# Hybrid trunk forward pass: HGRN recurrence, biased causal attention, feed-forward, RMS normalization

A Trainium2 kernel in Tile, and a series of changes to it. Each change is traced through the code, then its result is given.

Weights stream from HBM on the sync queue into six `raw` slots (two more are cut from `bt` after attention), and ScalarE and VectorE split them into high and low float32r parts whose products TensorE sums in PSUM. The Python class `Order` keeps one list of waiting operations per engine, records readers and writers on each `Buf`, and emits an operation when its dependencies have ended and its slots are free. `Ring` and `alias` let several tags share slots through one common `past` list. `attend` runs once for each of eight heads: scores, relative bias from `bt`, softmax with its maximum subtracted, transposition of the probabilities, and the product with the values. Up to the last feed-forward, residual sums stay feature-major in `hT`, and `Stats` accumulates the squares for each normalization but the final one.

## The inputs

The reference program's inputs, by name, type and shape:

~~~text
x: float32 [1, 256, 1024]
norm_mix: float32 [2, 1024]
norm_ffn: float32 [2, 1024]
hgrn_w_in: float32 [1, 1024, 4096]
hgrn_lb_logits: float32 [2, 1024]
hgrn_out_norm: float32 [1, 1024]
hgrn_w_out: float32 [1, 1024, 1024]
moba_w_in: float32 [1, 1024, 3072]
moba_w_out: float32 [1, 1024, 1024]
rel_bias_table: float32 [32, 8]
ffn_w13: float32 [2, 1024, 5632]
ffn_w2: float32 [2, 2816, 1024]
final_norm: float32 [1024]
~~~

## The kernel

This version passes the check below. Parts that the changes do not touch are left out, as marked.

~~~python
from contextlib import ExitStack
import concourse.bass as bass
import concourse.tile as tile
from concourse import mybir
from concourse._compat import with_exitstack
from concourse.masks import make_identity
FT = mybir.dt.float32
FR = mybir.dt.float32r
I32 = mybir.dt.int32
U8 = mybir.dt.uint8
U16 = mybir.dt.uint16
AF = mybir.ActivationFunctionType
OP = mybir.AluOpType
P = 128
S = 256
D = 1024
DFF = 2816
NH = 8
KT = D // P
FTN = DFF // P
EPS = 1e-6
SCALE = float(P) ** -0.5
MASKED = -1.0e30
MAGIC = 0x5F3759DF
CHUNK = 1024
SUB = 1024
FIRST = (512, 512, 512, 512)
PARTS = {0: 2, 4: 2, 5: 2}
LEVELS = (2, 4, 8, 16)
JOINT = {4: 20, 8: 24, 16: 32, 32: 48, 64: 0}
SHIFTS = (("k1", 0), ("q2", 0), ("k2", 0), ("q16", 0), ("k16", 0), ("q8", 8), ("k8", 8), ("q4", 12), ("k4", 12),
          ("q64", 16), ("k64", 32), ("q32", 48), ("k32", 48))
EVEN = slice(56, 56 + P)
NOH = 640
REP = 16
BUCKET_STARTS = tuple(range(17)) + (21, 27, 35, 46, 59, 77, 99, 128, 166, 216)
def quad(layer, k):
    return [("ffn_w2", layer, k + a, 512 * b, 512) for a, b in ((0, 1), (1, 0), (1, 1), (0, 0))]
def weight_plan():
    plan = []
    def token_major(name, c0):
        for k in range(KT - 2):
            for nh in range(2):
                plan.append((name, 0, k, c0 + 512 * nh, 512))
        for nh in range(2):
            for k in (KT - 2, KT - 1):
                plan.append((name, 0, k, c0 + 512 * nh, 512))
    def column(name, layer, c0, ks=range(KT)):
        for k in ks:
            plan.append((name, layer, k, c0, P))
    def rows(name, layer, k):
        for j in range(KT):
            plan.append((name, layer, k, P * j, P))
    def last_rows(name, layer, nk):
        for j in range(KT):
            column(name, layer, P * j, (nk - 2, nk - 1))
    def all_rows(name):
        for k in range(KT - 2):
            rows(name, 0, k)
        last_rows(name, 0, KT)
# ... lines 61 to 76 left out
    token_major("hgrn_w_in", 2 * D)
    for h in range(NH):
        column("hgrn_w_in", 0, D + P * h)
        column("hgrn_w_in", 0, P * h)
# ... lines 81 to 83 left out
    token_major("moba_w_in", 2 * D)
    for h in range(NH):
        column("moba_w_in", 0, P * h)
        column("moba_w_in", 0, D + P * h)
# ... lines 88 to 90 left out
NCOLS = sum(p[4] for p in weight_plan())
NCHUNK = NCOLS // CHUNK
assert NCHUNK * CHUNK == NCOLS
class Buf:
    def __init__(self, ring):
        self.ring, self.tile, self.readers, self.writers, self.held = ring, None, [], [], False
    def __getitem__(self, i):
        return self.tile[i]
class Ring:
    def __init__(self, make, bufs):
        self.make, self.bufs, self.past = make, bufs, []
    def new(self, held=False):
        b = Buf(self)
        b.held = held
        return b
class Slots:
    def __init__(self, tiles):
        self.slots = [[t, None, True] for t in tiles]
    def new(self, held=False):
        b = Buf(self)
        b.held = held
        return b
    def first(self, order):
        best = None
        for s in self.slots:
            t = None if not s[2] else 0.0 if s[1] is None else order.done(s[1])
            if t is not None and (best is None or t < best[0]):
                best = t, s
        return best
    def take(self, b, order):
        s = self.first(order)[1]
        b.tile, s[1] = s[0], b
class Op:
    __slots__ = ("eng", "cost", "fn", "deps", "alloc", "due", "seq", "end", "nbytes", "early", "after")
class Order:
    LAT = 130.0
    WINDOW = 450.0
    EARLY = 1500.0
    def __init__(self):
        self.clock = {"V": 0.0, "A": 0.0, "G": 0.0, "S": 0.0}
        self.now = 0.0
        self.tile = 0.0
        self.dma = 0.0
        self.wait = {"V": [], "A": [], "G": [], "S": [], "T": []}
        self.seq = 0
    def op(self, eng, cost, fn, reads=(), writes=(), alloc=(), due=0.0, nbytes=0, early=None):
        o = Op()
        o.early = self.EARLY if early is None else early
        o.after = None
        o.eng, o.cost, o.fn, o.alloc, o.nbytes = eng, cost, fn, tuple(alloc), nbytes
        o.due, o.end, o.seq = self.tile + due, None, self.seq
        self.seq += 1
        deps = []
        for b in reads:
            deps += b.writers
        for b in writes:
            deps += b.readers
        o.deps = [d for d in dict.fromkeys(deps)]
        for b in reads:
            b.readers.append(o)
        for b in tuple(writes) + o.alloc:
            b.writers.append(o)
        self.wait[eng].append(o)
        return o
    def free_at(self, ring):
        if isinstance(ring, Slots):
            got = ring.first(self)
            return None if got is None else got[0]
        if len(ring.past) < ring.bufs:
            return 0.0
        return self.done(ring.past[-ring.bufs])
    def done(self, b):
# ... lines 163 to 165 left out
        for u in b.readers + b.writers:
            if u.end is None:
                return None
            t = max(t, u.end)
        return t
    def ready(self, o):
        if o.after is not None and o.after.end is None:
            return None
        t = 0.0
        for d in o.deps:
            if d.end is None:
                return None
            t = max(t, d.end)
        for b in o.alloc:
            f = self.free_at(b.ring)
# ... lines 181 to 184 left out
    def emit(self, o, t):
# ... lines 186 to 194 left out
        o.end = end
        self.wait[o.eng].remove(o)
        for b in o.alloc:
            if isinstance(b.ring, Slots):
# ... lines 199 to 202 left out
        o.fn()
    def pick(self, eng, limit):
        best = None
        for o in self.wait[eng]:
            if best is not None and (o.due, o.seq) > (best[0].due, best[0].seq):
                continue
# ... lines 209 to 227 left out
    def need(self, cond):
        for _ in range(20000):
# ... lines 230 to 238 left out
            for eng in self.clock:
                self.clock[eng] = max(self.clock[eng], self.now - 500.0)
        raise RuntimeError([(o.eng, o.due, o.fn) for w in self.wait.values() for o in w][:20])
    def written(self, *bufs):
        def cond():
# ... lines 244 to 252 left out
        self.need(cond)
    def main(self, cost, tiles=0.0):
        self.now += cost
        self.tile += tiles
    def flush(self):
        while any(self.wait.values()):
            self.pump()
            self.now += 25.0
def cv(n, fast=False):
    return ((n / 2 if fast else n) + 66) / 0.96
def ca(n, ptr=0):
    return n / 1.2 + 93 + 93 * ptr
def cg(n):
    return 150 + 2.1 * n
def ct(n):
    return 4 * max(n, P) / 2.4 + 3
MM = 109.2
@with_exitstack
def hybrid_trunk(ctx: ExitStack, tc: tile.TileContext, wts, xT, par, gfin, tab, masks, out):
    nc = tc.nc
    V, A, G, T = nc.vector, nc.scalar, nc.gpsimd, nc.tensor
    ctx.enter_context(tc.manual_schedule())
    sb = ctx.enter_context(tc.tile_pool(name="sb", bufs=1))
    ps = ctx.enter_context(tc.tile_pool(name="ps", bufs=4, space=bass.MemoryType.PSUM))
    dr = ctx.enter_context(tc.tile_pool(name="dr", bufs=1, space=bass.MemoryType.DRAM))
    od = Order()
    rings = {}
    def cut(b, off, *dims):
        t = b.tile if hasattr(b, "ring") else b
        return bass.AP(tensor=t.tensor, offset=t.offset + off, ap=[list(t.ap[0])] + [list(d) for d in dims])
    def ring(tag, shape, bufs, dt=FT):
        if tag not in rings:
            rings[tag] = Ring(lambda: sb.tile(shape, dt, name=tag, tag=tag, bufs=bufs), bufs)
        return rings[tag]
    def new(tag, shape, bufs=1, dt=FT, held=False):
        return ring(tag, shape, bufs, dt).new(held)
    def alias(tag, other, shape, dt=FT):
        o = rings[other]
        rings[tag] = Ring(lambda: sb.tile(shape, dt, name=tag, tag=other, bufs=o.bufs), o.bufs)
        rings[tag].past = o.past
    def inside(tag, c0, n, bufs, b, shift=0):
        turn = [0]
        def make():
            turn[0] += 1
            c = c0 + shift + n * ((turn[0] - 1) % bufs)
            return b.tile[:, c:c + n]
        rings[tag] = Ring(make, bufs)
        return c0 + n * bufs
    def lay_out():
        lead = sb.tile([P, 96], FT, name="lead")
        for t in ("whi", "wlo"):
            ring(t, [P, SUB], NSUB, FR).make()
        sb.tile([P, 48], FT, name="gap")
# ... lines 306 to 309 left out
        b.tile = sb.tile([P, 14 * 2 * S], FT, name="qk", tag="qk", bufs=1)
# ... lines 311 to 314 left out
    def fixed(tag, shape, dt=FT):
        b = new(tag, shape, 1, dt)
        b.tile = b.ring.make()
        return b
    for g in "AB":
        rings["ps" + g] = Ring(lambda g=g: ps.tile([P, 512], FT, name="ps" + g, tag=g, bufs=4), 4)
    def bank(g, held=False):
        return rings["ps" + g].new(held)
    def main_bank(g):
        b = bank(g, held=True)
        r = b.ring
        od.need(lambda: od.free_at(r))
        b.tile = r.make()
        r.past.append(b)
        return b
    class Mark:
        def __init__(self, end):
            self.end = end
    def wrote(b):
        b.writers = [Mark(od.now)]
    plan = weight_plan()
    RAW, NSUB = 6, 6
    lead = lay_out()
    rings["raw"] = Slots([sb.tile([P, SUB], FT, name=f"raw{i}") for i in range(RAW)])
    wsum = sb.tile([P, SUB], FT, name="wsum")
# ... lines 340 to 351 left out
    def add_sub(kind, si, o, n, tiles):
        nonlocal at
        subs.append((kind, si, o, n, at))
        at += tiles
# ... lines 356 to 373 left out
    def make_subs(upto):
        while ws["made"] < min(upto, len(subs)):
# ... lines 376 to 387 left out
            if i == 0:
                def begin(h=h, r=src, n=n):
                    V.tensor_copy(h[:, :n // 2], r[:, :n // 2])
                    A.activation(h[:, n // 2:n], r[:, n // 2:n], AF.Copy)
                    for fn in behind_first:
                        fn()
                ws["A"] = od.op("V", cv(n, True), begin, reads=[src], alloc=[h], due=due - 10)
                each = 2
            else:
                each = 1
                oa = od.op("A", ca(n), lambda h=h, r=src, o=o, n=n: A.activation(h[:, :n], r[:, o:o + n], AF.Copy),
                      reads=[src], alloc=[h], due=due)
            def low(h=h, lo=lo, r=src, o=o, m=n // each, each=each):
                for c in range(0, m * each, m):
                    V.tensor_tensor(lo[:, c:c + m], r[:, o + c:o + c + m], h[:, c:c + m].bitcast(FT), op=OP.subtract)
# ... lines 403 to 415 left out
        def start():
            n = m // parts
            for o in range(0, m, n):
                nc.sync.dma_start(r[:, o:o + n], wts[c0 // CHUNK, :, c0 % CHUNK + o:c0 % CHUNK + o + n])
# ... lines 420 to 443 left out
        def __init__(self, i, c, n):
            self.i, self.c, self.n = i, c, n
        @property
        def hi(self):
            od.written(hi_b[self.i])
            return hi_b[self.i][:, self.c:self.c + self.n]
        @property
        def lo(self):
            od.written(lo_b[self.i])
            return lo_b[self.i][:, self.c:self.c + self.n]
    keep = {"from": None}
    def piece(name, layer, k, c0, n):
        assert plan[ws["piece"]] == (name, layer, k, c0, n), (plan[ws["piece"]], (name, layer, k, c0, n))
        ws["piece"] += 1
        return sub_piece("", n)
# ... lines 459 to 469 left out
    def free_subs(upto):
        for j in range(max(0, upto - 12), upto):
            if hi_b[j].held:
                hi_b[j].held = lo_b[j].held = False
                hi_b[j].readers.append(Mark(od.now))
                lo_b[j].readers.append(Mark(od.now))
    def mm(o, a, b, start=False, stop=False):
        T.matmul(o, a, b, start=start, stop=stop, skip_group_check=True)
    class X:
        def __init__(self, tag, k, bufs=2):
            self.h = new(f"{tag}h{k}", [P, S], bufs, FR, held=True)
            self.l = new(f"{tag}l{k}", [P, S], bufs, FR, held=True)
        @property
        def hi(self):
            od.written(self.h)
            return self.h.tile
        @property
        def lo(self):
            od.written(self.l)
            return self.l.tile
        def free(self):
            for b in (self.h, self.l):
                b.held = False
                b.readers.append(Mark(od.now))
    def mm_w(o, w, x, start=False, stop=False):
# ... lines 495 to 500 left out
        od.pump()
    def mm_x(o, x, w, tt, start=False, stop=False, cost=2 * MM, tiles=2.0):
        c = slice(tt * P, tt * P + P)
        mm(o, x.hi[:, c], w.hi, start=start)
# ... lines 505 to 511 left out
    warm = sb.tile([P, 1], FT, name="warm")
    ones128 = sb.tile([P, P], FT, name="ones128")
# ... lines 514 to 516 left out
    mhalf = sb.tile([P, 2], FT, name="mhalf")
    V.memset(mhalf, -0.5)
    ident = sb.tile([P, P], FT, name="ident")
# ... lines 520 to 527 left out
    class Issued:
        def __init__(self, si):
            self.si = si
        @property
        def end(self):
            o = loads.get(self.si)
            return None if o is None or o.end is None else 0.0
    def parameters():
        A.dma_start(pv.tile, par)
        A.activation(warm, warm, AF.Copy)
    od.op("S", 60, parameters, writes=[pv], nbytes=32768, due=-100)
    ahead = sb.tile([P, 4, 1], FT, name="ahead")
    od.op("S", 60, lambda: A.dma_start(ahead, wts[1:5, :, 0:1].rearrange("c p x -> p c x")), nbytes=2048, due=-99)
    hT = sb.tile([P, KT, S], FT, name="hT")
# ... lines 542 to 548 left out
    NMK = 2 * P + 64 * 2 * len(LEVELS)
# ... lines 550 to 562 left out
    sb.tile([P, 8], FT, name="gap3")
# ... lines 564 to 566 left out
    def split_x(x, k, g, due):
        hi, lo, h = x[k].h, x[k].l, hb[k]
        od.op("A", ca(S, 1), lambda: A.activation(hi.tile, hT[:, k, :], AF.Copy, scale=gain(g)[:, k:k + 1]),
              reads=[h, pv], alloc=[hi], due=due)
        low = lambda: V.scalar_tensor_tensor(lo.tile, hT[:, k, :], gain(g)[:, k:k + 1], hi.tile.bitcast(FT),
                                             op0=OP.mult, op1=OP.subtract)
        od.op("V", 396, (lambda: behind_first.append(low)) if g == k == 0 else low, reads=[h, pv, hi], alloc=[lo],
              due=due + .1)
    class Stats:
        def __init__(self):
            self.acc = None
        def add(self, fn, n, bs, due):
            if self.acc is None:
                self.acc = a = new("sqacc", [P, 512], 2)
                od.op("A", ca(n), lambda: A.activation(a[:, :n], fn(), AF.Square), reads=bs, alloc=[a], due=due)
            else:
                a = self.acc
                s = new("sq", [P, 512], 2)
                od.op("A", ca(n), lambda: A.activation(s[:, :n], fn(), AF.Square), reads=bs, alloc=[s], due=due)
                od.op("V", cv(n), lambda: V.tensor_tensor(a[:, :n], a[:, :n], s[:, :n], op=OP.add),
                      reads=[s, a], writes=[a], due=due)
        def add_half(self, i, fn, bs, due):
            c = slice(i % 2 * S, i % 2 * S + S)
            if i % 2 == 0:
# ... lines 591 to 600 left out
        def finish(self, g, due, pow_cost=500, settle=None, place=None):
            a = self.acc
            b = bank(g)
            od.op("V", cv(S), lambda: V.tensor_tensor(a[:, :S], a[:, :S], a[:, S:], op=OP.add), reads=[a], writes=[a],
                  due=due)
            def sums():
                for tt in range(2):
                    mm(b[:, tt:tt + 1], a[:, tt * P:tt * P + P], ones, start=(tt == 0), stop=True)
            od.op("T", 430, sums, reads=[a], alloc=[b], due=due, early=700.0)
            v = new("nv", [P, 2], 2)
            od.op("V", 80, lambda: V.tensor_scalar(v.tile, b[:, :2], 1.0 / D, EPS, op0=OP.mult, op1=OP.add),
                  reads=[b], alloc=[v], due=due - 40)
            self.col = y = new("ny", [P, 2], 4)
            od.op("G", pow_cost, lambda: G.tensor_tensor(y.tile, v.tile, mhalf, op=OP.pow), reads=[v], alloc=[y], due=due)
            c = bank(g)
            def spread():
                for tt in range(2):
                    T.transpose(c[:, tt * P:tt * P + P], y[:, tt:tt + 1].to_broadcast([P, P]), ident)
                if settle:
                    x = settle().h.tile
                    mm(c[:, S:S + 2], x[:, :P], x[:, :2], start=True, stop=True)
            o = od.op("T", 220, spread, reads=[y], alloc=[c], due=due, early=700.0)
            if place:
                o.deps.append(place)
            self.row = r = new("rrow", [P, S], 2)
            od.op("A", ca(S), lambda: A.activation(r.tile, c[:, :S], AF.Copy), reads=[c], alloc=[r], due=due - 40)
    def residual(i, b, x, g, stats, row, due):
        h2 = hT[:, 2 * i:2 * i + 2, :]
        flat = lambda: b[:, :].rearrange("p (j t) -> p j t", j=2)
        if row is not None:
            t = new("yt", [P, 2, S], 2)
            od.op("V", cv(512), lambda: V.tensor_tensor(t.tile, flat(), row.tile.unsqueeze(1).to_broadcast([P, 2, S]),
                                                        op=OP.mult), reads=[b, row], alloc=[t], due=due)
            od.op("V", cv(512), lambda: V.tensor_tensor(h2, t.tile, h2, op=OP.add), reads=[t], writes=hb[2 * i:2 * i + 2], due=due)
        else:
            od.op("V", cv(512), lambda: V.tensor_tensor(h2, flat(), h2, op=OP.add), reads=[b], writes=hb[2 * i:2 * i + 2], due=due)
        for k in (2 * i, 2 * i + 1):
            split_x(x, k, g, due)
        stats.add(lambda: h2.rearrange("p j t -> p (j t)"), 512, hb[2 * i:2 * i + 2], due + 8)
    def out_rows(name, layer, k, us, banks, nk, done, begin=None):
        if k == nk - 2:
            return
        ks = (k - 1, k) if k == nk - 1 else (k,)
        for j in range(KT):
            b, s = banks[j // 2], (j % 2) * S
            for kk in ks:
                mm_w(b[:, s:s + S], piece(name, layer, kk, P * j, P), us[kk] if j or not begin else begin,
                     start=(kk == 0 and j % 2 == 0),
                     stop=(kk == nk - 1))
            if k == nk - 1 and j % 2:
                wrote(b)
                done(j // 2)
                b.held = False
        for kk in ks:
            us[kk].free()
    def token_major(name, c0, x, g, evac, late, order=(("hi", "hi"), ("lo", "hi"), ("hi", "lo"))):
        banks = [[main_bank(g) for _ in range(2)] for _ in range(2)]
        for k in range(KT - 2):
            for nh in range(2):
                steps = [[(of, part, tt, 0, 512)] for of, part in order for tt in range(2)]
                if not ws["piece"]:
# ... lines 662 to 665 left out
                w = piece(name, 0, k, c0 + 512 * nh, 512)
                if k < late:
                    for step in steps:
                        for of, part, tt, o, n in step:
                            mm(banks[nh][tt][:, o:o + n], getattr(x[k], of)[:, tt * P:tt * P + P],
                               getattr(w, part)[:, o:o + n], start=(k == o == 0 and (of, part) == ("hi", "hi")))
                        od.main(2 * MM, 2 / 3)
# ... lines 673 to 676 left out
        for nh in range(2):
            keep["from"] = ws["sub"]
            w = [piece(name, 0, k, c0 + 512 * nh, 512) for k in (KT - 2, KT - 1)]
            for tt in range(2):
                b = banks[nh][tt]
                for n, k in enumerate((KT - 2, KT - 1)):
                    mm_x(b[:, :], x[k], w[n], tt, stop=(n == 1))
                wrote(b)
# ... lines 685 to 688 left out
    def feature_major(name, layer, c0, x, g):
        b = main_bank(g)
        for k in range(KT):
            mm_w(b[:, :S], piece(name, layer, k, c0, P), x[k], start=(k == 0), stop=(k == KT - 1))
        wrote(b)
        b.held = False
        return b
# ... lines 696 to 731 left out
    def evac_i(nh, tt, b):
        od.op("A", ca(512, 1), lambda: A.activation(ii[:, tt, 512 * nh:512 * nh + 512], b[:, :], AF.Copy,
                                                    scale=st0.col[:, tt:tt + 1]),
              reads=[b, st0.col], writes=[ii], due=4)
# ... lines 736 to 750 left out
    class Core:
# ... lines 752 to 776 left out
                def prod(a=a, t=t):
                    v = a.tile.rearrange("p (b z) -> p b z", z=2)
                    G.tensor_tensor(t.tile, v[:, :, 0], v[:, :, 1], op=OP.mult)
# ... lines 780 to 797 left out
        def gate(self, b):
            so = self.so
            b, src = normed(self.h, b, 12)
            od.op("A", ca(S), lambda: A.activation(so.tile, src(), AF.Sigmoid), reads=[b], alloc=[so], due=12)
        def step(self, m, due):
            Q, K, tot = self.Q, self.K, self.tot[m]
            if m < 64:
# ... lines 805 to 846 left out
            def last():
                A.activation(q[:, :64], Q[:, P:192], AF.Copy, scale=tot[:, 3:4])
                A.activation(q[:, 64:], Q[:, 192:], AF.Copy)
                A.activation(k[:, :64], k[:, :64], AF.Copy, scale=tot[:, 1:2])
            od.op("A", 3 * ca(64) + 186, last, reads=[Q, k, tot], writes=[k], alloc=[q], due=due)
        def scores(self, due):
            h, Q, K, mov = self.h, self.Q, self.K, self.mov
            pm = pms[h % 2]
            moff = {m: 2 * P + P * i for i, m in enumerate(LEVELS)}
            def take(m, src):
                d = ((2 * m, 64 // m), (1, m))
                V.copy_predicated(cut(pm, m, (S - m, 2), *d), cut(mk, moff[m], (64, 2), (m, 64 // m), (1, m)), src)
            def level(b, c, m):
                mm(b[:, c:c + P], joint(K[m], m), second(Q[m], m), start=True, stop=True)
            b0 = bank("A")
            ev = self.even
            def s0():
                for a, (c, to) in enumerate(((64, 64), (S, 192))):
                    mm(b0[:, to:to + P].rearrange("p (y x) -> p y x", y=2), K[2][:, a * P:a * P + P],
                       cut(mov, c, (P, 2), (1, 64)), start=True, stop=True)
            od.op("T", 2 * ct(P), s0, reads=[K[2], mov], alloc=[b0], due=due)
            def s0e():
                v = b0[:, :384].rearrange("p (a y x) -> p a y x", a=2, y=3)[:, :, 0:3:2]
                V.copy_predicated(pm[:, 0:3:2].rearrange("p a (x z) -> p a z x", z=2),
                                  mk[:, :2 * P].rearrange("p (a z x) -> p a z x", a=2, z=2), v)
# ... lines 872 to 892 left out
            def far():
                for r, n, a, t, c in ((0, 32, 0, 32, 0), (64, 32, 0, 96, 32), (32, 32, 2, 0, 64), (96, 32, 2, 64, 96),
                                      (0, 64, 0, 64, P), (64, 64, 2, 0, 192)):
                    A.activation(pm[r:r + n, a, t:t + n], b3[r:r + n, c:c + n], AF.Copy)
                A.activation(pm[:, 1, :], b3[:, 2 * P:3 * P], AF.Copy)
# ... lines 898 to 900 left out
            def values():
                mm(b4[:, :S], ii[:, 0, hs], pm[:, 0:2, :].rearrange("p a t -> p (a t)"), start=True)
                mm(b4[:, P:S], ii[:, 1, hs], pm[:, 2, :], stop=True)
# ... lines 904 to 917 left out
    for i, (tag, n, pad) in enumerate((("sgf", S, 16), ("ff", S, 48), ("mov", 512, 56))):
        sb.tile([P, pad], FT, name=f"gap{i}")
# ... lines 920 to 940 left out
    class Again:
        @property
        def tile(self):
            if not hasattr(self, "made"):
                self.made = sb.tile([P, NOH], FR, name="again", tag="be", bufs=1)
            return self.made
    def again(tag, past):
        b = Again()
        for i, part in enumerate("hl"):
            inside(f"d{part}{tag}", 32 + S * i, S, 1, b)
            rings[f"d{part}{tag}"].past += past
    def copied(tag, x):
        y = X("d", tag, 1)
        for a, b in ((x.h, y.h), (x.l, y.l)):
            od.op("G", cg(S), lambda a=a, b=b: G.tensor_copy(b.tile, a.tile), reads=[a], alloc=[b], due=20)
        return y
    def spread_table():
        G.memset(e[:, S:511], MASKED)
        G.tensor_copy(cut(e, 511, (1, REP)), tb[:, :REP])
        G.tensor_copy(cut(e, 255, (-1, REP)), tb[:, :REP])
        for b in range(REP, len(BUCKET_STARTS)):
            lo = BUCKET_STARTS[b]
            ends = [min(x, (*BUCKET_STARTS, S)[b + 1]) for x in (S, P + 1)]
            if ends[0] == ends[1]:
                n = ends[0] - lo
                G.tensor_copy(cut(e, 256 - lo - n, (255 + 2 * lo + n, 2), (1, n)), cut(tb, b, (0, 2), (0, n)))
                continue
            for n, at in ((ends[0] - lo, 256 - ends[0]), (ends[1] - lo, 511 + lo)):
                if n > 0:
                    G.tensor_copy(cut(e, at, (1, n)), cut(tb, b, (0, n)))
    od.op("G", 3000, spread_table, reads=[tb], writes=[e], due=0)
    again("u", [])
    twin = copied("u", us[KT // 2])
    class Hidden:
        @property
        def tile(self):
            if not hasattr(self, "made"):
                self.made = sb.tile([P, 14 * 2 * S], FR, name="hx", tag="qk", bufs=1)
            return self.made
    hx, at = Hidden(), 0
    for n in range(7):
        for part in "hl":
            at = inside(f"h{part}{n}", at, S, 2, hx)
            rings[f"h{part}{n}"].past += [old, old]
    alias("lg", "mov", [P, 512])
    alias("pt", "sq", [P, 512])
    x1 = {k: X("x", k) for k in range(KT)}
    st1 = Stats()
    banks = [main_bank("B") for _ in range(4)]
    for k in range(KT):
        out_rows("hgrn_w_out", 0, k, us, banks, KT, lambda i: residual(i, banks[i], x1, 2, st1, sto.row, 4 * i),
                 twin if k == KT // 2 else None)
    twin.free()
    class Place:
        end = None
    place = Place()
    st1.finish("B", 30, place=place)
    scr = dr.tile([P, NOH], FT, name="scr")
    scr_b = Buf(None)
    rings["be"] = Ring(None, 1)
    flat = Ring(lambda t=sb.tile([P, 2 * S], U16, name="flat"): t, 1)
    turns = [sb.tile([P, 2 * S], U16, name=f"turns{i}") for i in range(2)]
    rings["turns"] = Ring(lambda: turns[len(rings["turns"].past) % 2], 2)
    sb.tile([P, P], FT, name="rest")
    od.op("G", 1000, lambda: G.dma_start(scr, e.tile), reads=[e], writes=[scr_b], nbytes=4 * P * NOH, due=80)
    heads3 = lambda r, n, j: bt[r:r + n, :].rearrange("p (h j s) -> p h j s", h=NH, j=3)[:, :, j]
    rows = lambda off, step, n: bass.AP(tensor=scr.tensor, offset=scr.offset + off, ap=[[step, n], [REP * NOH, NH], [1, P]])
    c = 0
    for i, p in enumerate(plan):
        if p[0] == "ffn_w13":
            break
        c += p[4]
    at = [si for si, (c0, _) in enumerate(segs) if c0 >= c][0]
    TABLES = (18, 20, 21, 22, 23) + 8 * (71,) + 5 * (72,)
    tables = [(r, 64, 1, rows(r, 1, 64)) for r in range(0, P, 64)]
    tables += [(r, REP, j, rows(off - r, NOH - 1, REP)) for r in range(0, P, REP) for j, off in ((0, 255), (2, 511))]
    for i, (r, n, j, src) in enumerate(tables):
        od.op("S", 60, lambda r=r, n=n, j=j, src=src: nc.sync.dma_start(heads3(r, n, j), src), reads=[scr_b], writes=[bt],
              nbytes=4096 * n, due=0).deps.append(Issued(at + TABLES[i]))
    def first_four(layer, bk, x, hidden):
        for k in range(KT - 2):
            w = {}
            keep["from"] = ws["sub"]
            for j in range(4):
                for half in range(2):
                    w[j, half] = piece("ffn_w13", layer, k, half * DFF + P * j, P)
                    o = bk[j][:, half * S:half * S + S]
                    mm(o, w[j, half].hi, x[k].hi, start=(k == 0 and half == 0))
                    od.main(MM)
                    mm(o, w[j, half].lo, x[k].hi)
                    od.main(MM, .67)
                    place.end = 0.0 if (j, half) == (3, 0) else None
                    od.pump()
            for j in range(4):
                for half in range(2):
                    mm(bk[j][:, half * S:half * S + S], w[j, half].hi, x[k].lo)
                    od.main(MM, .33)
                od.pump()
            keep["from"] = None
            free_subs(ws["sub"])
        for j in range(4):
            for half in range(2):
                for k in (KT - 2, KT - 1):
                    mm_w(bk[j][:, half * S:half * S + S], piece("ffn_w13", layer, k, half * DFF + P * j, P), x[k],
                         stop=(k == KT - 1))
            wrote(bk[j])
            hidden(j, bk[j])
            bk[j].held = False
    rings["be"].past.append(twin.l)
    again("x", [])
    def gate_up(layer, j, b, x, begin):
        for half in range(2):
            for k in range(KT):
                mm_w(b[:, half * S:half * S + S], piece("ffn_w13", layer, k, half * DFF + P * j, P), x[k] if k or half else begin,
                     start=(k == 0 and half == 0), stop=(k == KT - 1))
        wrote(b)
    alias("uu", "mov", [P, 512])
    alias("gu", "sqacc", [P, 512])
    alias("wdiff", "yt", [P, 512])
    alias("yq", "yt", [P, 512])
    QUADS = (FTN - 4) // 2
    class Strassen:
# ... lines 1063 to 1097 left out
        def wait_fold(self, nh, tt):
            for i in (2, 3):
                if self.final[nh, tt] is self.m[i]:
                    od.need(lambda: self.read[i][0].end)
        def hidden(self, j, b, copied):
# ... lines 1103 to 1125 left out
            self.split(self.hs[j], u, lambda: u.tile, S, due + 4)
        def split(self, x, b, src, n, due):
            hi, lo = x.h, x.l
            r = (lambda t: t) if n != "z" else lambda t: t.rearrange("p (z t) -> p z t", z=2)
# ... lines 1130 to 1164 left out
        def fold(self, i, *to):
            m, col = self.m[i], self.stats.col
            for tt, nh, plus in to:
# ... lines 1168 to 1171 left out
                self.filled.add((tt, nh))
                def add(c=c, at=at, tt=tt, first=first):
                    if first:
                        V.tensor_scalar(at(), m[:, :], c[:, tt:tt + 1], None, op0=OP.mult)
                    else:
                        V.scalar_tensor_tensor(at(), m[:, :], c[:, tt:tt + 1], at(), op0=OP.mult, op1=OP.add)
# ... lines 1178 to 1182 left out
                self.read.setdefault(i, []).append(o)
        def early(self, p):
            x = self.ops[p]
            self.product(p, 1, x["d"], 0, sub_piece("D", 512))
# ... lines 1187 to 1192 left out
            if p == QUADS - 1:
                self.behind = splits[w.i + 8]
        def late(self, p):
            x = self.ops[p]
            w = sub_piece("S", SUB)
# ... lines 1198 to 1230 left out
        def turn():
            for j in range(2):
                for tt in range(2):
                    c = 256 * (i % 2) + P * j
                    T.transpose(b[:, S * j + P * tt:S * j + P * tt + P], quadrants[tt, nh][1]()[:, c:c + P], ident)
# ... lines 1236 to 1260 left out
    def evac_v(nh, tt, b):
        if tt == 0:
            for h in range(4 * nh, 4 * nh + 4):
# ... lines 1264 to 1267 left out
                o = od.op("V", cv(P) + 60, lambda w=w, c=c: V.scalar_tensor_tensor(
                    w[:, P:], b[:, c], st2.col[:, 0:1], w[:, :P].bitcast(FT), op0=OP.mult, op1=OP.subtract),
                    reads=[b, st2.col, w], writes=[w], due=4)
            return
        od.op("A", ca(512, 1), lambda: A.activation(vv[:, tt, 512 * nh:512 * nh + 512], b[:, :], AF.Copy,
                                                    scale=st2.col[:, tt:tt + 1]), reads=[b, st2.col], writes=[vv], due=4)
    token_major("moba_w_in", 2 * D, x2, "A", evac_v, 1, (("hi", "hi"), ("hi", "lo"), ("lo", "hi")))
    ao = {}
    def attend(h, qb, kb):
        hs = slice(h * P, h * P + P)
        q, k = new("sgf", [P, S], 2), new("ff", [P, S], 2)
        kh, kl, qs, ph, pl = (rings[f"hl{i}"].new() for i in range(1, 6))
        od.op("V", 396, lambda: V.scalar_tensor_tensor(q.tile, qb[:, :S], SCALE, st2.row.tile, op0=OP.mult, op1=OP.mult),
              reads=[qb, st2.row], alloc=[q], due=2)
        od.op("V", cv(S), lambda: V.tensor_tensor(k.tile, kb[:, :S], st2.row.tile, op=OP.mult), reads=[kb, st2.row],
              alloc=[k], due=4)
        od.op("A", ca(S), lambda: A.activation(kh.tile, k.tile, AF.Copy), reads=[k], alloc=[kh], due=5)
        od.op("A", ca(P), lambda: A.activation(qs[:, :P], q[:, P:], AF.Copy), reads=[q], alloc=[qs], due=5)
        od.op("V", cv(P), lambda: V.tensor_tensor(qs[:, P:], q[:, P:], qs[:, :P].bitcast(FT), op=OP.subtract),
              reads=[q, qs], writes=[qs], due=5)
        od.op("V", cv(S), lambda: V.tensor_tensor(kl.tile, k.tile, kh.tile.bitcast(FT), op=OP.subtract),
              reads=[k, kh], alloc=[kl], due=5)
        lgb, ptb = rings["lg"].new(), rings["pt"].new()
        lg = lambda c: lgb.tile[:, c]
        pt = lambda c: ptb.tile[:, c]
        mx, sm = new("mx", [P, 2], 2), new("sm", [P, 2], 2)
        parts = ((0, slice(0, P), slice(h * 384, h * 384 + P)), (1, slice(P, 384), slice(h * 384 + P, h * 384 + 384)))
        b = bank("B")
        def scores():
            mm(b[:, :P], q[:, :P], k[:, :P], start=True)
            mm(b[:, P:384], qs[:, :P], kh.tile)
            mm(b[:, P:384], qs[:, P:], kh.tile)
            mm(b[:, P:384], qs[:, :P], kl.tile, stop=True)
        od.op("T", ct(P) + 3 * MM, scores, reads=[q, k, qs, kh, kl], alloc=[b], due=8)
        def logits():
            for tt, c, hc in parts:
                V.tensor_tensor_reduce(lg(c), b[:, c], bt[:, hc], 1.0, -3.0e38, OP.add, OP.max, mx[:, tt:tt + 1])
            V.tensor_scalar(mx.tile, mx.tile, -1.0, None, op0=OP.mult)
        od.op("V", cv(P) + cv(S) + 200, logits, reads=[b, bt], alloc=[lgb, mx], due=10)
        def exps():
            for tt, c, _ in parts:
                A.activation(lg(c), lg(c), AF.Exp, bias=mx[:, tt:tt + 1], accum_out=sm[:, tt:tt + 1])
        od.op("A", 1000, exps, reads=[lgb, mx], writes=[lgb], alloc=[sm], due=12)
        def norm():
            V.reciprocal(sm.tile, sm.tile)
            for tt, c, _ in parts:
                V.tensor_scalar(lg(c), lg(c), sm[:, tt:tt + 1], None, op0=OP.mult)
        od.op("V", 500, norm, reads=[lgb, sm], writes=[lgb], due=14)
        b2 = bank("B")
        def flip():
            for i in range(3):
                T.transpose(b2[:, i * P:i * P + P], lg(slice(i * P, i * P + P)), ident)
        od.op("T", 330, flip, reads=[lgb], alloc=[b2], due=16)
        od.op("A", ca(S), lambda: A.activation(ph.tile, b2[:, :S], AF.Copy), reads=[b2], alloc=[ph], due=18)
        od.op("A", ca(P), lambda: A.activation(pt(slice(0, P)), b2[:, S:384], AF.Copy), reads=[b2], alloc=[ptb], due=18)
        od.op("V", cv(S), lambda: V.tensor_tensor(pl.tile, b2[:, :S], ph.tile.bitcast(FT), op=OP.subtract),
              reads=[b2, ph], alloc=[pl], due=18)
        b3 = bank("B")
        def values():
            w = vsplit[h]
            mm(b3[:, P:S], vv[:, 1, hs], pt(slice(0, P)), start=True)
            mm(b3[:, :S], w[:, :P], ph.tile)
            mm(b3[:, :S], w[:, P:], ph.tile)
            mm(b3[:, :S], w[:, :P], pl.tile, stop=True)
        od.op("T", ct(P) + 3 * MM, values, reads=[vv, vsplit[h], ptb, ph, pl], alloc=[b3], due=20)
        ao[h] = X("x", h)
        hi, lo = ao[h].h, ao[h].l
        od.op("A", ca(S), lambda: A.activation(hi.tile, b3[:, :S], AF.Copy), reads=[b3], alloc=[hi], due=22)
        od.op("V", cv(S), lambda: V.tensor_tensor(lo.tile, b3[:, :S], hi.tile.bitcast(FT), op=OP.subtract),
              reads=[b3, hi], alloc=[lo], due=22)
    for h in range(NH):
        qb = feature_major("moba_w_in", 0, P * h, x2, "A")
        kb = feature_major("moba_w_in", 0, D + P * h, x2, "A")
        attend(h, qb, kb)
    for k in range(KT):
        x2[k].free()
    x3 = {k: X("x", k) for k in range(KT)}
    st3 = Stats()
    banks3 = [main_bank("A") for _ in range(4)]
    for k in range(KT):
        out_rows("moba_w_out", 0, k, ao, banks3, KT, lambda i: residual(i, banks3[i], x3, 3, st3, None, 4 * i))
    st3.finish("A", 14)
    for i in (1, 2):
        rings["raw"].slots.append([bt.tile[:, D * i:D * i + D], None, True])
    gf = Buf(None)
    gf.tile = bt.tile[:, :D]
    od.op("S", 60, lambda: A.dma_start(gf.tile, gfin.to_broadcast([P, D])), writes=[bt], nbytes=524288, due=60)
    ht = new("ii", [P, 2, D])
    words = lambda t: t.bitcast(U16)
    def flip_h(k):
        a, b, due = flat.new(), rings["turns"].new(), 60 + 24 * k
        od.op("A", ca(2 * S), lambda: A.activation(a.tile.rearrange("p (z t) -> p z t", z=2),
                                                   words(hT[:, k, :]).rearrange("p (t z) -> p z t", z=2), AF.Copy),
              reads=hb[k:k + 1], alloc=[a], due=due)
        od.op("S", 60, lambda: nc.sync.dma_start(b.tile.rearrange("p (c f) -> p c f", c=4), a.tile, transpose=True),
              reads=[a], alloc=[b], nbytes=131072, due=due)
        o = od.op("A", ca(2 * S), lambda: A.activation(
            words(ht[:, :, k * P:k * P + P]).rearrange("p a (f z) -> p a f z", z=2),
            b.tile.rearrange("p (z a f) -> p a f z", z=2, a=2), AF.Copy), reads=[b], due=due + 12,
            **(dict(writes=[ht]) if k else dict(alloc=[ht])))
        if k:
            o.deps.append(ht.writers[0])
    for k in range(KT):
        flip_h(k)
    final, folds, roots, halves = {}, {}, [], []
    FIN = (((1, 0, 512), (0, 0, 512)), ((1, 0, 256), (0, 0, 512), (1, 256, 256)))
    class Final:
        def __init__(self, tt):
            self.tt = tt
            self.y = new("raw", [P, SUB], RAW)
            self.g = new("raw", [P, SUB], RAW)
            self.s = new("fs", [P, 3], 2)
        def part(self, i):
            nh, o, n = FIN[self.tt][i]
            y, s, tt, b = self.y, self.s, self.tt, final[nh, self.tt]
            c = slice(512 * nh + o, 512 * nh + o + n)
            sq = new("sq", [P, 512], 2)
            due = 10 * tt + i
            def add():
                V.scalar_tensor_tensor(y[:, c], b[:, o:o + n], st3.col[:, tt:tt + 1], ht[:, tt, c], op0=OP.mult, op1=OP.add)
            op = od.op("V", cv(n), add, reads=[b, st3.col, ht], due=due,
                       **(dict(alloc=[y]) if i == 0 else dict(writes=[y])))
            q = od.op("A", ca(n, 1), lambda: A.activation(sq[:, :n], y[:, c], AF.Square, accum_out=s[:, i:i + 1]),
                      due=due, **(dict(alloc=[sq, s]) if i == 0 else dict(alloc=[sq], writes=[s])))
            if (tt, i) == (1, 0):
                q.deps.append(roots[0])
            last = tt == 1 and i == len(FIN[tt]) - 1
            m = od.op("V" if last else "G", cv(n) if last else cg(n), lambda: (V if last else G).tensor_tensor(
                self.g[:, c], y[:, c], gf[:, c], op=OP.mult), reads=[gf], due=due, **(dict(alloc=[self.g]) if i == 0 else dict(writes=[self.g])))
            for z in (q, m):
                z.deps.append(op)
            op.deps += folds.get((tt, nh), [])
            if i == len(FIN[tt]) - 2:
                self.w = w = new("fw", [P, 3], 2)
                od.op("V", 80, lambda: V.tensor_scalar(w[:, :1], s[:, :1], s[:, 1:2] if i else 0.0, D * EPS, op0=OP.add,
                                                       op1=OP.add),
                      reads=[s], alloc=[w], due=due)
        def end(self):
            y, s, tt, w = self.y, self.s, self.tt, self.w
            z, a = new("fz", [P, 1], 2), new("fa", [P, 1], 2)
# ... lines 1408 to 1427 left out
                    def second(due, c=c):
                        od.op("A", ca(512, 1), lambda: A.activation(y[:, c], self.g[:, c], AF.Copy, scale=z.tile),
                              reads=[z, self.g], writes=[y], due=due).deps.append(roots[1])
                        od.op("S", 60, lambda: nc.sync.dma_start(out[:P, c], y[:, c]), reads=[y], nbytes=512 * 512, due=due)
# ... lines 1432 to 1473 left out
def kernel(**inputs):
# ... lines 1475 to 1489 left out
    aps = [nc.dram_tensor(n, v.shape, mybir.dt.from_np(v.dtype), kind="ExternalInput").ap() for n, v in arrays.items()]
    aps.append(nc.dram_tensor("out_0_dram", (S, D), FT, kind="ExternalOutput").ap())
# ... lines 1492 to 1496 left out
~~~

## The check

Each version is built for the chip and then run in the instruction-level simulator with its race detector on. The run must end, and the outputs must be finite and agree with the reference within bounds. A version can fail by a data race (a PSUM bank conflict among them), a semaphore race, a deadlock, NaN or inf, wrong values, a read of memory that it has not written, or a refusal by the build. The simulator fills memory that was never written with NaN and refuses most reads of bytes that still belong to an earlier tile. Tile gives a tile its slot at its first write; tiles of one tag take their slots in the order in which the code first writes them, while other ready work may be reordered; a deadlock over slots is found when the kernel is built.

## Change 1, to the kernel above

~~~diff
--- before.py
+++ after.py
@@ -637,6 +637,7 @@
         for k in (2 * i, 2 * i + 1):
             split_x(x, k, g, due)
         stats.add(lambda: h2.rearrange("p j t -> p (j t)"), 512, hb[2 * i:2 * i + 2], due + 8)
+    words = lambda t: t.bitcast(U16)
     def out_rows(name, layer, k, us, banks, nk, done, begin=None):
         if k == nk - 2:
             return
@@ -1313,19 +1314,22 @@
             for tt, c, _ in parts:
                 V.tensor_scalar(lg(c), lg(c), sm[:, tt:tt + 1], None, op0=OP.mult)
         od.op("V", 500, norm, reads=[lgb, sm], writes=[lgb], due=14)
-        b2 = bank("B")
-        def flip():
-            for i in range(3):
-                T.transpose(b2[:, i * P:i * P + P], lg(slice(i * P, i * P + P)), ident)
-        od.op("T", 330, flip, reads=[lgb], alloc=[b2], due=16)
-        od.op("A", ca(S), lambda: A.activation(ph.tile, b2[:, :S], AF.Copy), reads=[b2], alloc=[ph], due=18)
-        od.op("A", ca(P), lambda: A.activation(pt(slice(0, P)), b2[:, S:384], AF.Copy), reads=[b2], alloc=[ptb], due=18)
-        od.op("V", cv(S), lambda: V.tensor_tensor(pl.tile, b2[:, :S], ph.tile.bitcast(FT), op=OP.subtract),
-              reads=[b2, ph], alloc=[pl], due=18)
+        pf, pm = new("yq", [P, 512], 2), new("gu", [P, 512], 2)
+        od.op("A", ca(768), lambda: A.activation(words(pf[:, :384]).rearrange("p (z s) -> p z s", z=2),
+                                                 words(lg(slice(0, 384))).rearrange("p (s z) -> p z s", z=2), AF.Copy),
+              reads=[lgb], alloc=[pf], due=16)
+        od.op("S", 60, lambda: nc.sync.dma_start(words(pm[:, :384]).rearrange("p (c t) -> p c t", c=6), words(pf[:, :384]),
+                                                 transpose=True), reads=[pf], alloc=[pm], nbytes=196608, due=10)
+        od.op("A", ca(768), lambda: A.activation(words(pt(slice(0, 384))).rearrange("p (t z) -> p t z", z=2),
+                                                 words(pm[:, :384]).rearrange("p (z t) -> p t z", z=2), AF.Copy), reads=[pm],
+              alloc=[ptb], due=17)
+        od.op("A", ca(S), lambda: A.activation(ph.tile, pt(slice(0, S)), AF.Copy), reads=[ptb], alloc=[ph], due=18)
+        od.op("V", cv(S), lambda: V.tensor_tensor(pl.tile, pt(slice(0, S)), ph.tile.bitcast(FT), op=OP.subtract),
+              reads=[ptb, ph], alloc=[pl], due=18)
         b3 = bank("B")
         def values():
             w = vsplit[h]
-            mm(b3[:, P:S], vv[:, 1, hs], pt(slice(0, P)), start=True)
+            mm(b3[:, P:S], vv[:, 1, hs], pt(slice(S, 384)), start=True)
             mm(b3[:, :S], w[:, :P], ph.tile)
             mm(b3[:, :S], w[:, P:], ph.tile)
             mm(b3[:, :S], w[:, :P], pl.tile, stop=True)
~~~

In `attend`, the three TensorE transposes through `b2` become a 16-bit split into `pf`, one DMA transpose into `pm` and a copy rejoining the halves in `ptb`. Two things are to be checked: whether `ptb` holds the three transposed blocks where `ph`, `pl` and `pt(slice(S, 384))` read them, and whether `pf` and `pm` take the `yt` and `sqacc` slots only after their earlier users finish.

After `norm`, `lgb` holds three 128-column blocks: queries 0 to 127 on keys 0 to 127, then queries 128 to 255 on keys 0 to 127 and on keys 128 to 255. The first copy puts half z of column s at 16-bit column 384z + s of `pf`. The DMA moves `pf[t, 128c + p]` to `pm[p, 128c + t]`, with c = 3z + i. The rejoin then makes column 128i + t of `ptb`, partition p, equal to `lgb[t, 128i + p]`. Integers below 65536 survive ScalarE's fp32 exactly. So `ph` and `pl` read blocks 0 and 1, and `pt(slice(S, 384))` reads block 2, which belongs with `vv[:, 1, hs]`.

`alias("yq", "yt", [P, 512])` and `alias("gu", "sqacc", [P, 512])` share `past` with their owners. `free_at` returns `self.done(ring.past[-ring.bufs])`, and `done` returns None while any user has `u.end is None`. Each new tile therefore waits for that slot's previous users. `reads=[pf]`, `reads=[pm]` and `reads=[ptb]` order the chain, and `words` is bound above `out_rows`, before the head loop.

Verdict: it passes the check.

Result: the version passed the check.

## Change 2, on top of change 1

~~~diff
--- before.py
+++ after.py
@@ -1329,7 +1329,7 @@
         b3 = bank("B")
         def values():
             w = vsplit[h]
-            mm(b3[:, P:S], vv[:, 1, hs], pt(slice(S, 384)), start=True)
+            mm(b3[:, P:S], vv[:, 1, hs], pt(slice(0, P)), start=True)
             mm(b3[:, :S], w[:, :P], ph.tile)
             mm(b3[:, :S], w[:, P:], ph.tile)
             mm(b3[:, :S], w[:, :P], pl.tile, stop=True)
@@ -1357,7 +1357,6 @@
     gf.tile = bt.tile[:, :D]
     od.op("S", 60, lambda: A.dma_start(gf.tile, gfin.to_broadcast([P, D])), writes=[bt], nbytes=524288, due=60)
     ht = new("ii", [P, 2, D])
-    words = lambda t: t.bitcast(U16)
     def flip_h(k):
         a, b, due = flat.new(), rings["turns"].new(), 60 + 24 * k
         od.op("A", ca(2 * S), lambda: A.activation(a.tile.rearrange("p (z t) -> p z t", z=2),
~~~

The first matmul of `values` now reads its probabilities from `pt(slice(0, P))`, and the second definition of `words`, before `flip_h`, is removed. Two things are to be checked: whether columns 0 to `P` of `ptb` hold the transposed block that belongs with `vv[:, 1, hs]`, and whether the definition of `words` above `out_rows` is in scope for `flip_h`.

The rejoining activation writes columns 0 to 383 of `ptb`, block i at column 128i. Block 0 is queries 0 to 127 on keys 0 to 127; block 2, at `S` to 384, is queries 128 to 255 on keys 128 to 255. For token tile `tt` = 1, `evac_v` fills `vv[:, tt, ...]`, so `vv[:, 1, hs]` holds the values of keys 128 to 255, and the matmul's output `b3[:, P:S]` is queries 128 to 255.

With `pt(slice(0, P))`, value row 128 + p is weighted by the probability of query t on key p, not of query 128 + t on key 128 + p. The columns are written and `ptb` stands in `reads`, so the data is finite and ordered, but it is the wrong block. The later `ph` and `pl` matmuls add the right first-tile part on top. Every head carries the error into output rows 128 to 255 through `moba_w_out`.

`words` above `out_rows` is at the level of `hybrid_trunk` and is bound before `flip_h` queues anything, so that place holds.

Verdict: it gives wrong values.

Result: the version gave wrong values.

~~~text
output 0 (1, 256, 1024): relative error 4.153e-01 (under 2e-2 is asked for); farthest at (0, 226, 103): -3.5138394832611084 for 4.049324035644531
~~~

## Change 3, to the kernel above

~~~diff
--- before.py
+++ after.py
@@ -1325,7 +1325,7 @@
         b3 = bank("B")
         def values():
             w = vsplit[h]
-            mm(b3[:, P:S], vv[:, 1, hs], pt(slice(0, P)), start=True)
+            mm(b3[:, P:S], vv[:, 1, hs], pt(slice(S, 384)), start=True)
             mm(b3[:, :S], w[:, :P], ph.tile)
             mm(b3[:, :S], w[:, P:], ph.tile)
             mm(b3[:, :S], w[:, :P], pl.tile, stop=True)
~~~

The first matmul of `values` in `attend` takes its moving operand from `pt(slice(S, 384))` instead of `pt(slice(0, P))`. Two things are to be checked: whether columns `S` to 384 of `ptb` are written for this head before the matmul reads them, and whether those columns hold the transposed block from `b2[:, S:384]` that `vv[:, 1, hs]` must multiply.

`alias("pt", "sq", [P, 512])` gives `ptb` a slot of tag `sq`, 512 columns wide. In `attend` one operation writes `ptb`: the activation into `pt(slice(0, P))`, columns 0 to 127. The earlier owners of these slots include the `sq` tiles of `Stats.add`. `st1` is fed by four `residual` calls with n = 512; the first takes `sqacc`, and the other three write `s[:, :n]`, which covers both slots over their full width.

For head 0, ScalarE writes 128 columns and `ptb` takes its slot. `Order` emits `values` after that write through `reads`, which names the buffer and not its columns. Its first matmul then reads columns 256 to 383, which `ptb` has never written and whose bytes still belong to an `sq` tile. The simulator refuses that read.

At the second place, the block from `b2[:, S:384]` lies in columns 0 to 127. Columns 256 to 383 hold squares left by a normalization, so a chip would also compute wrong values. The refusal is met first, before any output is compared.

Verdict: it reads memory that it has not written, or goes out of bounds.

Result: the version read memory that it had not written, or went out of bounds.

~~~text
RuntimeError: Attempt to read data for sbuf tensor pt_4711 (id: 630) accessed memory that's potentially conflicting with
  - sq_4338 (line 285, id: 587)
~~~
